# A change to a kernel

A Trainium2 kernel in Tile. Each change is traced through the code before it is run; then its result is given, and at the end why.

## The inputs

From the reference program:

~~~python
D_MODEL = 1024
BATCH = 1
SEQ = 256
DEPTH = 2
D_FF = 2816
NORM_EPS = 1e-5
CONV_W = 3
HEAD_SIZE = 64
N_HEADS = D_MODEL // HEAD_SIZE
D_DECAY_LORA = 64
D_AAA_LORA = 64
D_MV_LORA = 32
D_GATE_LORA = 160
GN_EPS = 64e-5
N_MIX = 6
N_CONV = (DEPTH + 1) // 2
N_RWKV = DEPTH // 2
N_VRES = max(N_RWKV - 1, 0)
kernel_name = "hybrid_shortconv_rwkv7_macaron"
_drawn_inputs = setup_inputs
def setup_inputs(seed: int = 0) -> dict:
    key = jax.random.key(seed)
    ks = iter(jax.random.split(key, 40))
    nrm = lambda shape, scale: jax.random.normal(next(ks), shape, jnp.float32) * scale
    uni = lambda shape, lo, hi: jax.random.uniform(next(ks), shape, jnp.float32, lo, hi)
    D, F, H, N = D_MODEL, D_FF, N_HEADS, HEAD_SIZE
    R = N_RWKV
    return {
        "x": nrm((BATCH, SEQ, D), 1.0),
        "norm_g": 1.0 + nrm((DEPTH, 3, D), 0.02),
        "final_g": 1.0 + nrm((D,), 0.02),
        "ffn_w_gu": nrm((DEPTH, 2, D, 2 * F), D ** -0.5),
        "ffn_w_d": nrm((DEPTH, 2, F, D), F ** -0.5),
        "conv_w_in": nrm((N_CONV, D, 3 * D), D ** -0.5),
        "conv_w": nrm((N_CONV, CONV_W, D), CONV_W ** -0.5),
        "conv_w_out": nrm((N_CONV, D, D), D ** -0.5),
        "rwkv_mu": uni((R, N_MIX, D), 0.0, 1.0),
        "rwkv_w_rkv": nrm((R, 3, D, D), D ** -0.5),
        "rwkv_w0": uni((R, D), -5.0, 1.0),
        "rwkv_w1": nrm((R, D, D_DECAY_LORA), D ** -0.5),
        "rwkv_w2": nrm((R, D_DECAY_LORA, D), 0.1 * D_DECAY_LORA ** -0.5),
        "rwkv_a0": nrm((R, D), 0.1),
        "rwkv_a1": nrm((R, D, D_AAA_LORA), D ** -0.5),
        "rwkv_a2": nrm((R, D_AAA_LORA, D), 0.1 * D_AAA_LORA ** -0.5),
        "rwkv_g1": nrm((R, D, D_GATE_LORA), D ** -0.5),
        "rwkv_g2": nrm((R, D_GATE_LORA, D), D_GATE_LORA ** -0.5),
        "rwkv_k_k": 0.85 + nrm((R, D), 0.02),
        "rwkv_k_a": 1.0 + nrm((R, D), 0.02),
        "rwkv_r_k": nrm((R, H, N), 0.1),
        "rwkv_ln_w": 1.0 + nrm((R, D), 0.02),
        "rwkv_ln_b": nrm((R, D), 0.02),
        "rwkv_w_o": nrm((R, D, D), D ** -0.5),
        "rwkv_v0": 1.0 + nrm((N_VRES, D), 0.1),
        "rwkv_v1": nrm((N_VRES, D, D_MV_LORA), D ** -0.5),
        "rwkv_v2": nrm((N_VRES, D_MV_LORA, D), 0.1 * D_MV_LORA ** -0.5),
    }
def setup_inputs(seed=0):
    import zlib
    import numpy as np
    out = dict(_drawn_inputs(seed))
    spreads = {}
    factors = {'final_g': 21.532,
     'rwkv_w1': 8.0,
     'rwkv_w2': 8.0,
     'rwkv_a0': 2.925,
     'rwkv_a1': 4.096,
     'rwkv_a2': 3.281,
     'rwkv_k_k': 200.0,
     'rwkv_k_a': 6.442,
     'rwkv_ln_w': 58.918,
     'rwkv_ln_b': 61.254}
    for name, (base, spread) in spreads.items():
        noise = np.random.default_rng([zlib.crc32(name.encode()), seed]).standard_normal(out[name].shape)
        drawn = base * np.exp(spread * noise) if base else spread * noise
        out[name] = __import__('jax').numpy.asarray(drawn.astype(out[name].dtype))
    for name, factor in factors.items():
        out[name] = (out[name] * factor).astype(out[name].dtype)
    return out
~~~

## The kernel

This version passes the check below. Parts that the changes do not touch are left out, as marked.

~~~python
from contextlib import ExitStack, contextmanager
import concourse.bass as bass
import concourse.tile as tile
from concourse import mybir
from concourse._compat import with_exitstack
from concourse.masks import make_identity
F32 = mybir.dt.float32
F32R = mybir.dt.float32r
AF = mybir.ActivationFunctionType
ALU = mybir.AluOpType
AX = mybir.AxisListType
T = 256
D = 1024
F = 2816
H = 16
KT = D // 128
FT = F // 128
KAPPA = 0.6065306597126334
class Trunk:
    def __init__(self, ctx, tc, bufs):
        self.tc, self.nc = tc, tc.nc
        nc = tc.nc
        self.const = ctx.enter_context(tc.tile_pool(name="const", bufs=1))
        self.rwp = ctx.enter_context(tc.tile_pool(name="rwp", bufs=1))
# ... lines 25 to 31 stand in the diff
        self.x = self.const.tile([128, 2, D], F32, name="x")
        self.nhalf = self.fixed_cols(8)
        nc.gpsimd.memset(self.nhalf, -0.5)
    def load(self, dst, src):
        return self.tc.keep_in_program_order(self.nc.sync.dma_start(dst, src))
    def fixed_cols(self, n):
        c0 = self.fixed_used
        self.fixed_used += n
        return self.fixed[:, c0:c0 + n]
    @contextmanager
    def wide_weights(self):
        with self.tc.tile_pool(name="wp", bufs=1, reuse_waits="tile") as self.wp:
            yield
    @contextmanager
    def banks(self, **bufs):
        with self.tc.tile_pool(name="ps", bufs=1, space=bass.MemoryType.PSUM, reuse_waits="tile") as ps:
            self.ps, self.bank_bufs = ps, bufs
            yield
    def bank(self, tag, name=None):
        return self.ps.tile([128, 512], F32, tag=tag, name=name or tag, bufs=self.bank_bufs[tag])
    def mm_bank(self, name):
        return self.bank("mm", name)
    def tr_bank(self, name):
        return self.trp.tile([128, 512], F32, tag="tr", name=name, bufs=2)
    def weights(self, src, shape, name):
        nc = self.nc
        raw = self.wp.tile(shape, F32, tag="raw", name="raw_" + name, bufs=self.raw_bufs)
        if isinstance(src, tuple):
            self.load(raw[:, :, 0], src[0])
            self.load(raw[:, :, 1], src[1])
        else:
            self.load(raw, src)
        hi = self.wp.tile(shape, F32R, tag="whi", name="hi_" + name, bufs=self.hi_bufs)
        lo = self.wp.tile(shape, F32R, tag="wlo", name="lo_" + name, bufs=self.lo_bufs)
        nc.scalar.copy(hi, raw)
        nc.vector.tensor_tensor(lo, raw, hi.bitcast(F32), ALU.subtract)
        return hi, lo
    def product(self, out, xh, xl, wh, wl, start, stop):
        mm = self.nc.tensor.matmul
        mm(out, xh, wh, start=start, stop=False)
        mm(out, xh, wl, start=False, stop=False)
        mm(out, xl, wh, start=False, stop=stop)
    def split(self, hi, lo, src):
        self.nc.scalar.copy(hi, src)
        self.nc.vector.tensor_tensor(lo, src, hi.bitcast(F32), ALU.subtract)
    def wide(self, shape, name, tag="xg", bufs=3):
        return self.front.tile(shape, F32, name=name, tag=tag, bufs=bufs)
    def bcast_row(self, row, name):
# ... lines 80 to 115 stand in the diff
        for n in groups:
            ws = [self.weights(w[(k0 + kc * i) * 128:(k0 + kc * i + kc) * 128, :].rearrange("(k p) n -> p k n", p=128),
                               [128, kc, D], "o") for i in range(n)]
            for t in range(2):
                for h in range(2):
                    for i in range(n):
                        wh, wl = ws[i]
                        for j in range(kc):
                            k = k0 + kc * i + j
# ... lines 125 to 140 stand in the diff
            for c in range(FT // 2):
                ps = [self.mm_bank(f"gu{t}") for t in range(2)]
                for kh in range(2):
                    wh, wl = self.weights(tuple(wv[:, 4 * kh:4 * kh + 4, u * F + c * 256:u * F + c * 256 + 256] for u in range(2)),
                                          [128, 4, 2, 256], "gu")
                    for t in range(2):
                        ts = slice(t * 128, t * 128 + 128)
                        for j in range(4):
                            k = 4 * kh + j
                            self.product(ps[t], xh[:, k, ts], xl[:, k, ts],
                                         wh[:, j].rearrange("p u f -> p (u f)"), wl[:, j].rearrange("p u f -> p (u f)"),
                                         k == 0, k == KT - 1)
                pt = self.tr_bank("aT").rearrange("p (j t) -> p j t", j=2)
                for t in range(2):
                    s = pool.tile([128, 256], F32, name="s", tag="s", bufs=2)
                    nc.scalar.activation(s, ps[t][:, 0:256], AF.Silu, scale=rstd[t])
                    a = pool.tile([128, 256], F32, name="a", tag="a", bufs=2)
                    nc.vector.scalar_tensor_tensor(a, ps[t][:, 256:512], rstd[t], s, ALU.mult, ALU.mult)
                    for j in range(2):
# ... lines 160 to 179 stand in the diff
            wv = w_in.rearrange("(k p) f -> p k f", p=128)
            def project(cols, shape):
                ps = [self.mm_bank(f"ci{t}") for t in range(2)]
                for kh in range(2):
                    ks = slice(4 * kh, 4 * kh + 4)
                    src = [wv[:, ks, c0:c0 + n] for c0, n in cols]
                    wh, wl = self.weights(tuple(src) if len(src) > 1 else src[0], shape, "ci")
                    if len(src) > 1:
                        wh = wh.rearrange("p k u f -> p k (u f)")
                        wl = wl.rearrange("p k u f -> p k (u f)")
                    for t in range(2):
                        ts = slice(t * 128, t * 128 + 128)
                        for j in range(4):
                            k = 4 * kh + j
                            self.product(ps[t], xh[:, k, ts], xl[:, k, ts], wh[:, j], wl[:, j], k == 0, k == KT - 1)
                return ps
            for c in range(4):
                ps = project([(D + c * 256, 256), (2 * D + c * 256, 256)], [128, 4, 2, 256])
                pt = self.tr_bank("zT").rearrange("p (j t) -> p j t", j=2)
                for t in range(2):
                    s = pool.tile([128, 256], F32, name="s", tag="s", bufs=2)
                    nc.scalar.activation(s, ps[t][:, 0:256], AF.Copy, scale=rstd[t])
                    z = pool.tile([128, 256], F32, name="z", tag="z", bufs=2)
                    nc.vector.scalar_tensor_tensor(z, ps[t][:, 256:512], rstd[t], s, ALU.mult, ALU.mult)
                    for j in range(2):
                        nc.tensor.transpose(out=pt[:, j, t * 128:t * 128 + 128], in_=z[:, j * 128:(j + 1) * 128],
                                            identity=self.ident)
                for j in range(2):
                    k = 2 * c + j
                    nc.vector.tensor_scalar(cT[:, k], pt[:, j], cw[:, 2, k:k + 1], None, op0=ALU.mult)
                    nc.vector.scalar_tensor_tensor(cT[:, k, 1:], pt[:, j, :T - 1], cw[:, 1, k:k + 1], cT[:, k, 1:],
                                                   ALU.mult, ALU.add)
                    nc.vector.scalar_tensor_tensor(cT[:, k, 2:], pt[:, j, :T - 2], cw[:, 0, k:k + 1], cT[:, k, 2:],
                                                   ALU.mult, ALU.add)
            for c in range(2):
                ps = project([(c * 512, 512)], [128, 4, 512])
                b = pool.tile([128, 2, 512], F32, name="b", tag="b", bufs=2)
                for t in range(2):
                    nc.scalar.activation(b[:, t], ps[t], AF.Copy, scale=rstd[t])
                for i in range(2):
                    pt = self.tr_bank("bT").rearrange("p (j t) -> p j t", j=2)
                    for t in range(2):
                        for j in range(2):
                            jj = 2 * i + j
                            nc.tensor.transpose(out=pt[:, j, t * 128:t * 128 + 128],
                                                in_=b[:, t, jj * 128:jj * 128 + 128], identity=self.ident)
                    ks = slice(4 * c + 2 * i, 4 * c + 2 * i + 2)
# ... lines 227 to 233 stand in the diff
        r0 = 0
        for src in src_list:
            s = src.rearrange("m (k p) -> (m k) p", p=128)
            self.load(v[r0:r0 + s.shape[0]], s)
            r0 += s.shape[0]
        pt = self.tr_bank("cvT")
        nc.tensor.transpose(out=pt[:, :rows], in_=v, identity=self.ident[:rows, :rows])
        vT = self.fixed_cols(rows)
        nc.vector.tensor_copy(vT, pt[:, :rows])
        return vT
    def wkv_constants(self):
        nc = self.nc
        sel = nc.gpsimd.affine_select
        def tri(op):
            m = self.fixed_cols(64)
            nc.gpsimd.memset(m, 1.0)
            for e in range(2):
                r = slice(64 * e, 64 * e + 64)
                sel(out=m[r], in_=m[r], pattern=[[1, 64]], base=0, channel_multiplier=-1, compare_op=op, fill=0.0)
            return m
        self.strict = tri(ALU.is_gt)
        self.incl = tri(ALU.is_ge)
        self.lev = {}
        for l in (1, 2, 4, 8, 16):
            self.lev[l] = m = self.fixed_cols(64)
            nc.gpsimd.memset(m, 0.0)
            for e in range(2):
                r = slice(64 * e, 64 * e + 64)
                v = m[r].rearrange("p (b h r) -> p b h r", h=2, r=l)[:, :, 0]
                nc.gpsimd.memset(v, 1.0)
                nb = 32 // l
                sel(out=v, in_=v, pattern=[[-2 * l, nb], [0, l]], base=-l, channel_multiplier=1,
                    compare_op=ALU.is_ge, fill=0.0)
                sel(out=v, in_=v, pattern=[[2 * l, nb], [0, l]], base=2 * l - 1, channel_multiplier=-1,
                    compare_op=ALU.is_ge, fill=0.0)
                sel(out=m[r], in_=m[r], pattern=[[-1, 64]], base=0, channel_multiplier=1,
                    compare_op=ALU.not_equal, fill=1.0)
        self.cum = self.fixed_cols(128)
        nc.gpsimd.memset(self.cum, 0.0)
        self.ind = self.fixed_cols(2)
        nc.gpsimd.memset(self.ind, 0.0)
        for e in range(2):
            r = slice(64 * e, 64 * e + 64)
            nc.gpsimd.tensor_copy(self.cum[r, r], self.incl[r])
            nc.gpsimd.memset(self.ind[r, e:e + 1], 1.0)
# ... lines 279 to 302 left out
    def wkv_prepare(self, pool, u, par, at, bt, kt, rt):
# ... lines 304 to 306 left out
        for i, pair in enumerate(((at, rt), (bt, kt))):
            pt = self.tr_bank("wT").rearrange("p (i q t) -> p i q t", i=2, q=2)
# ... lines 309 to 338 left out
        src = xr
        for l in (1, 2, 4, 8, 16, 32):
# ... lines 341 to 353 left out
            src = self.bank(f"xr{par}").rearrange("p (q i m) -> p q i m", q=4, i=2)
# ... lines 355 to 360 left out
    def wkv_chunk(self, pool, u, c, first, nxt, pc, y):
# ... lines 362 to 366 left out
        r1 = self.bank("r1").rearrange("p (q m) -> p q m", q=8)
        hy = self.bank("hy").rearrange("p (e q m) -> p e q m", e=2, q=4)
        both = [(p, e, slice(64 * e, 64 * e + 64)) for p in range(2) for e in range(2)]
# ... lines 370 to 372 left out
        nc.scalar.copy(rc, r1[:, 0:2])
        for p, e, re in both:
            nc.tensor.matmul(r1[re, 4 + p], tt[re, c, p], rc[re, p], start=True, stop=True)
        if not first:
            for i, (p, e, re) in enumerate(both):
                nc.tensor.matmul(hy[:, e, p], ar[:, c, p, e, e:e + 2], hvu[:, p, e], start=i == 0, stop=False)
        for e in range(2):
            re = slice(64 * e, 64 * e + 64)
            nc.vector.tensor_copy(hvu[re, :, e], r1[re, 4:6])
        for i, (p, e, re) in enumerate(both):
            nc.tensor.matmul(hy[:, e, p], s3[:, c, p, e], hvu[:, p, e], start=first and i == 0, stop=i == 3)
        for e in range(2):
            re, ro = slice(64 * e, 64 * e + 64), slice(64 - 64 * e, 128 - 64 * e)
            if nxt is not None:
                nc.vector.tensor_tensor(nxt[re, :, e], hy[re, e, 0:2], pc[re].unsqueeze(2).broadcast_to([64, 2, 64]),
                                        ALU.mult)
            nc.scalar.copy(self.tokens(y, c, e), hy[ro, e, 0:2])
    def narrow(self, src, shape, name, i):
        nc = self.nc
        raw = self.rwp.tile(shape, F32, tag="raw", name="raw_" + name, bufs=2)
        self.load(raw, src)
        lo = self.rwp.tile(shape, F32R, tag="wlo", name="lo_" + name, bufs=2)
        hi = self.rwp.tile(shape, F32R, tag="whi", name="hi_" + name, bufs=3)
# ... lines 396 to 405 stand in the diff
            gT = cp.tile([128, 2, T], F32, name="gT")
            lora = []
            for n in "wa":
                lT = cp.tile([65, T], F32, name=n + "T")
                nc.vector.memset(lT[64:65], 1.0)
                o = cp.tile([65, D], F32, name=n + "2")
                lora.append((lT, o))
            krv = {}
            def project(q, n, bank):
                wv = prm["w_rkv"]["rkv".index(n)].rearrange("(k p) f -> p k f", p=128)
                ps = self.bank(bank).rearrange("p (t n) -> p t n", t=2)
                xh, xl = xs[n]
                for k0 in (0, 4):
                    wh, wl = self.narrow(wv[:, k0:k0 + 4, q * 256:q * 256 + 256], [128, 4, 256], n, k0 // 4)
                    for t in range(2):
                        ts = slice(t * 128, t * 128 + 128)
                        for k in range(k0, k0 + 4):
                            self.product(ps[:, t], xh[:, k, ts], xl[:, k, ts], wh[:, k - k0], wl[:, k - k0],
                                         k == 0 and t == 0, k == KT - 1 and t == 1)
# ... lines 425 to 451 stand in the diff
            ts = slice(t * 128, t * 128 + 128)
            nc.vector.tensor_tensor(xx[:, :, ts], hT[:, :, ts], h0[:, :, ts], ALU.subtract)
        def mix(i, k0, n):
            m = pool.tile([128, n, T], F32, name="xs", bufs=3)
            for k in range(k0, k0 + n):
                nc.vector.scalar_tensor_tensor(m[:, k - k0], xx[:, k], mu[:, i, k:k + 1], h0[:, k],
                                               ALU.mult, ALU.add)
            return m
        def mix_split(i, n):
# ... lines 461 to 467 stand in the diff
            ps = [self.mm_bank("l") for _ in outs]
            for k0 in range(0, KT, 2):
                m = mix(i, k0, 2)
                for j in range(2):
                    c0 = 0
                    for z, o in zip(ps, outs):
                        wd = o.shape[0]
                        nc.tensor.matmul(z[:wd, 0:T], ws[:, k0 + j, c0:c0 + wd], m[:, j], start=k0 + j == 0,
# ... lines 476 to 499 stand in the diff
        s4 = lambda name, b=2: pool.tile([128, 4], F32, name=name, bufs=b)
        rows, us, o = {}, [], {}
        def row_tile(q, names):
            tl = self.wide([128, len(names), 256], "rows")
            for i, n in enumerate(names):
                self.load(tl[:, i], prm[n][q * 256:q * 256 + 256].partition_broadcast(128))
                rows[q, n] = tl[:, i]
        def start(n):
            q, t = divmod(n, 2)
            ts, cs = slice(t * 128, t * 128 + 128), slice(q * 256, q * 256 + 256)
            if t == 0:
                row_tile(q, ("k_k", "k_a", "r_k"))
                row_tile(q, ("ln_w", "ln_b"))
            u = dict(ar=self.ar[n % 3], bon=s4("bon", 4), hvu=[])
            us.append(u)
            u["s3"] = pool.tile([128, 2, 2, 2, 2, 64], F32, name="s3", bufs=3)
            k, r, v = (krv[q, i][:, t] for i in "krv")
            P, iP, PP, kk, b, am = (T2(i) for i in ("P", "iP", "PP", "kk", "b", "am"))
            sa = pool.tile([128, 2, 256], F32, name="sa")
            z = self.tr_bank("z").rearrange("p (i n) -> p i n", i=2)
            for i, (lT, w2) in enumerate(lora):
                nc.tensor.matmul(z[:, i], lT[:, ts], w2[:, cs], start=True, stop=True)
            nc.scalar.activation(sa, z, AF.Tanh, scale=0.5)
            nc.vector.tensor_scalar(sa, sa, 0.5, 0.5, op0=ALU.mult, op1=ALU.add)
            s, a = sa[:, 0], sa[:, 1]
            cp = self.tr_bank("cum")
# ... lines 526 to 529 left out
            tt(PP, cp[:, 0:256], s, ALU.subtract)
            nc.scalar.activation(P, cp[:, 0:256], AF.Exp, scale=-KAPPA)
            nc.scalar.activation(iP, cp[:, 0:256], AF.Exp, scale=KAPPA)
# ... lines 533 to 537 left out
            ss, rn = s4("ss4"), s4("rn4")
# ... lines 539 to 543 left out
            nc.vector.scalar_tensor_tensor(am, a, 1.0, rows[q, "k_a"], ALU.subtract, ALU.mult)
# ... lines 545 to 550 left out
            nc.gpsimd.tensor_tensor(am, am, rows[q, "r_k"], ALU.mult)
            nc.vector.tensor_reduce(u["bon"], hd(am), AX.X, ALU.add)
            for c in range(2):
                h = pool.tile([128, 2, 2, 64], F32, name="hvu", bufs=6)
                for e in range(2):
                    nc.scalar.copy(h[64 - 64 * e:128 - 64 * e, :, e], self.tokens(v, c, e))
                u["hvu"].append(h)
            self.wkv_prepare(pool, u, n % 2, PP, b, iP, P)
        def chain(n):
            u = us[n]
            u["y"] = T2("y", 2)
            for c in range(2):
                nxt = u["hvu"][1] if c == 0 else us[n + 1]["hvu"][0] if n % 2 == 0 else None
                self.wkv_chunk(pool, u, c, n % 2 == 0 and c == 0, nxt, u["pc"].rearrange("p (q c) -> p q c", q=2)[:, :, c],
                               u["y"])
        def finish(n):
            q, t = divmod(n, 2)
            ts, cs = slice(t * 128, t * 128 + 128), slice(q * 256, q * 256 + 256)
            u, v, y = us[n], krv[q, "v"][:, t], us[n]["y"]
            s1, s2, rn = s4("s1"), s4("s2"), s4("rn4")
            bv = T2("bv")
            nc.vector.tensor_reduce(s1, hd(y), AX.X, ALU.add)
            nc.vector.tensor_scalar(s1, s1, 1.0 / 64, None, op0=ALU.mult)
            tt(hd(y), hd(y), bc(s1), ALU.subtract)
            nc.scalar.activation(bv, y, AF.Square)
            nc.vector.tensor_reduce(s2, hd(bv), AX.X, ALU.add)
            nc.vector.tensor_scalar(s2, s2, 1.0 / 64, 64e-5, op0=ALU.mult, op1=ALU.add)
            nc.gpsimd.tensor_tensor(rn, s2, self.nhalf[:, 0:4], ALU.pow)
            tt(hd(y), hd(y), bc(rn), ALU.mult)
            tt(y, y, rows[q, "ln_w"], ALU.mult)
            nc.gpsimd.tensor_tensor(hd(bv), hd(v), bc(u["bon"]), ALU.mult)
            nc.gpsimd.tensor_tensor(bv, bv, rows[q, "ln_b"], ALU.add)
# ... lines 583 to 589 stand in the diff
            pt = self.tr_bank("oT").rearrange("p (k t) -> p k t", k=4)[:, 0:2]
# ... lines 591 to 613 stand in the diff
                    start(n + 2)
                finish(n)
            for f in fill[n]:
                if isinstance(f, tuple):
# ... lines 618 to 641 stand in the diff
def kernel(**inputs):
    import numpy as np
    import concourse.bacc as bacc
    from concourse.bass_utils import run_bass_kernel_spmd
    nc = bacc.Bacc("TRN2", target_bir_lowering=False, num_devices=1)
    arrays, args = {}, []
    for name in _INS:
        a = np.ascontiguousarray(inputs[name])
        arrays[f"in_{name}_dram"] = a
        args.append(nc.dram_tensor(f"in_{name}_dram", a.shape, mybir.dt.from_np(a.dtype), kind="ExternalInput").ap())
    args.append(nc.dram_tensor("out_0_dram", (1, T, D), F32, kind="ExternalOutput").ap())
    with tile.TileContext(nc, schedule_with_timeline_sim=True) as tc:
        trunk_kernel(tc, *args)
    r = run_bass_kernel_spmd(nc, [arrays], core_ids=[0])
    return r.results[0]["out_0_dram"]
~~~

## The check

Each version is built for the chip and then run in the instruction-level simulator with its race detector on. The run must end, and the outputs must be finite and agree with the reference within bounds. A version can fail by a data race, a semaphore race, a deadlock, NaN or inf, wrong values, a read of memory that it has not written, or a refusal by the build. The simulator fills memory that was never written with NaN and refuses most reads of bytes that still belong to an earlier tile. Tile gives a tile its slot at its first write; tiles of one tag take their slots in the order in which the code first writes them, while other ready work may be reordered; a deadlock over slots is found when the kernel is built.

## Change 1, to the kernel above

~~~diff
--- before.py
+++ after.py
@@ -25,7 +25,7 @@
         self.front = ctx.enter_context(tc.tile_pool(name="front", bufs=1))
         self.trp = ctx.enter_context(tc.tile_pool(name="trp", bufs=2, space=bass.MemoryType.PSUM))
         self.raw_bufs, self.hi_bufs, self.lo_bufs = bufs
-        self.fixed = self.const.tile([128, 812], F32, name="fixed")
+        self.fixed = self.const.tile([128, 786], F32, name="fixed")
         self.fixed_used = 0
         self.ident = self.fixed_cols(128)
         make_identity(nc, self.ident)
@@ -80,36 +80,79 @@
         g = self.wide([128, D], name, "g", 2)
         self.load(g, row.partition_broadcast(128))
         return g
-    def rstd_of(self, t):
+    def halves(self, t):
         nc, pool = self.nc, self.front
         junk = self.wide([128, D], "junk")
-        ss = pool.tile([128, 1], F32, name="ss", tag="ss", bufs=2)
-        nc.scalar.activation(junk, self.x[:, t], AF.Square, accum_out=ss)
-        ms = pool.tile([128, 1], F32, name="ms", tag="ms", bufs=2)
-        nc.vector.tensor_scalar(ms, ss, 1.0 / D, 1e-5, op0=ALU.mult, op1=ALU.add)
-        rs = pool.tile([128, 1], F32, name="rs", tag="rs", bufs=4)
-        nc.gpsimd.tensor_tensor(rs, ms, self.nhalf[:, 0:1], ALU.pow)
-        return rs
-    def norm_T(self, g):
-        nc = self.nc
+        ss = pool.tile([128, 2], F32, name="ss", tag="ss", bufs=2)
+        def half(h):
+            hs = slice(h * 512, h * 512 + 512)
+            nc.scalar.activation(junk[:, hs], self.x[:, t, hs], AF.Square, accum_out=ss[:, h:h + 1])
+        def rstd():
+            ms = pool.tile([128, 1], F32, name="ms", tag="ms", bufs=2)
+            nc.vector.tensor_tensor(ms, ss[:, 0:1], ss[:, 1:2], ALU.add)
+            nc.vector.tensor_scalar(ms, ms, 1.0 / D, 1e-5, op0=ALU.mult, op1=ALU.add)
+            rs = pool.tile([128, 1], F32, name="rs", tag="rs", bufs=4)
+            nc.gpsimd.tensor_tensor(rs, ms, self.nhalf[:, 0:1], ALU.pow)
+            return rs
+        return half, rstd
+    def norm_T(self, g_row):
+        nc = self.nc
+        g = self.bcast_row(g_row, "g")
         xh = self.front.tile([128, KT, T], F32R, name="xh")
         xl = self.front.tile([128, KT, T], F32R, name="xl")
-        rstd = []
-        for t in range(2):
-            xg = self.wide([128, D], "xg")
-            for h in range(2):
-                hs = slice(h * 512, h * 512 + 512)
-                nc.vector.tensor_tensor(xg[:, hs], self.x[:, t, hs], g[:, hs], ALU.mult)
-                pt = self.tr_bank(f"xT{t}{h}")
-                for j in range(4):
-                    nc.tensor.transpose(out=pt[:, j * 128:(j + 1) * 128],
-                                        in_=xg[:, h * 512 + j * 128:h * 512 + (j + 1) * 128],
-                                        identity=self.ident)
-                ks, ts = slice(4 * h, 4 * h + 4), slice(t * 128, t * 128 + 128)
-                self.split(xh[:, ks, ts], xl[:, ks, ts], pt.rearrange("p (k t) -> p k t", k=4))
-            rstd.append(self.rstd_of(t))
-        return xh, xl, rstd
-    def project_out(self, ah, al, kt, w, alpha, groups, kc=2):
+        rstd, now = [], {}
+        def step(t, h):
+            if h == 0:
+                now["xg"] = self.wide([128, D], "xg")
+                now["sq"] = self.halves(t)
+            xg, (half, rs) = now["xg"], now["sq"]
+            hs = slice(h * 512, h * 512 + 512)
+            nc.vector.tensor_tensor(xg[:, hs], self.x[:, t, hs], g[:, hs], ALU.mult)
+            pt = self.tr_bank(f"xT{t}{h}")
+            for j in range(4):
+                nc.tensor.transpose(out=pt[:, j * 128:(j + 1) * 128],
+                                    in_=xg[:, h * 512 + j * 128:h * 512 + (j + 1) * 128], identity=self.ident)
+            ks, ts = slice(4 * h, 4 * h + 4), slice(t * 128, t * 128 + 128)
+            self.split(xh[:, ks, ts], xl[:, ks, ts], pt.rearrange("p (k t) -> p k t", k=4))
+            half(h)
+            if h == 1:
+                rstd.append(rs())
+        return step, (xh, xl, rstd)
+    def norm_out(self, g_row, out):
+        nc = self.nc
+        g = self.bcast_row(g_row, "g")
+        now = {}
+        def step(t, h):
+            if h == 0:
+                now["sq"] = self.halves(t)
+            half, rstd = now["sq"]
+            half(h)
+            if h == 1:
+                rs = rstd()
+                y = self.wide([128, D], "y")
+                for i in range(2):
+                    hs = slice(i * 512, i * 512 + 512)
+                    nc.vector.scalar_tensor_tensor(y[:, hs], self.x[:, t, hs], rs, g[:, hs], ALU.mult, ALU.mult)
+                    nc.sync.dma_start(out[0, t * 128:t * 128 + 128, hs], y[:, hs])
+        return step, None
+    def norm_rows(self, g_row):
+        nc = self.nc
+        g = self.bcast_row(g_row, "g")
+        now, xn = {}, []
+        def step(t, h):
+            if h == 0:
+                now["sq"] = self.halves(t)
+            half, rstd = now["sq"]
+            half(h)
+            if h == 1:
+                rs = rstd()
+                y = self.wide([128, D], "xn")
+                for i in range(2):
+                    hs = slice(i * 512, i * 512 + 512)
+                    nc.vector.scalar_tensor_tensor(y[:, hs], self.x[:, t, hs], rs, g[:, hs], ALU.mult, ALU.mult)
+                xn.append(y)
+        return step, xn
+    def project_out(self, ah, al, kt, w, alpha, groups, step, kc=2):
         nc = self.nc
         acc = [[self.mm_bank(f"acc{t}{h}") for h in range(2)] for t in range(2)]
         k0 = 0
@@ -125,16 +168,15 @@
                             ts, hs = slice(t * 128, t * 128 + 128), slice(h * 512, h * 512 + 512)
                             self.product(acc[t][h], ah[:, k, ts], al[:, k, ts], wh[:, j, hs], wl[:, j, hs],
                                          k == 0, k == kt - 1)
+                    if k0 + kc * n == kt:
+                        xs = self.x[:, t, hs]
+                        nc.vector.scalar_tensor_tensor(xs, acc[t][h], alpha, xs, ALU.mult, ALU.add)
+                        step(t, h)
             k0 += kc * n
-        for t in range(2):
-            for h in range(2):
-                xs = self.x[:, t, h * 512:h * 512 + 512]
-                nc.vector.scalar_tensor_tensor(xs, acc[t][h], alpha, xs, ALU.mult, ALU.add)
-    def ffn(self, g_row, w_gu, w_d):
+    def ffn(self, normed, w_gu, w_d, follow):
         nc, tc = self.nc, self.tc
         with tc.tile_pool(name="ffn", bufs=1, reuse_waits="tile") as pool, self.banks(mm=6):
-            g = self.bcast_row(g_row, "g")
-            xh, xl, rstd = self.norm_T(g)
+            xh, xl, rstd = normed
             ah = pool.tile([128, FT, T], F32R, name="ah")
             al = pool.tile([128, FT, T], F32R, name="al")
             wv = w_gu.rearrange("(k p) f -> p k f", p=128)
@@ -160,20 +202,13 @@
                         nc.tensor.transpose(out=pt[:, j, t * 128:t * 128 + 128], in_=a[:, j * 128:(j + 1) * 128],
                                             identity=self.ident)
                 self.split(ah[:, 2 * c:2 * c + 2], al[:, 2 * c:2 * c + 2], pt)
-            self.project_out(ah, al, FT, w_d, 0.5, [1, 2, 2, 2, 2, 2])
-    def final(self, g_row, out):
-        nc, tc = self.nc, self.tc
-        g = self.bcast_row(g_row, "gf")
-        for t in range(2):
-            rs = self.rstd_of(t)
-            y = self.wide([128, D], "y")
-            nc.vector.scalar_tensor_tensor(y, self.x[:, t], rs, g, ALU.mult, ALU.mult)
-            nc.sync.dma_start(out[0, t * 128:t * 128 + 128, :], y)
-    def conv(self, g_row, w_in, cw, w_out):
+            step, out = follow()
+            self.project_out(ah, al, FT, w_d, 0.5, [1, 2, 2, 2, 2, 2], step)
+        return out
+    def conv(self, normed, w_in, cw, w_out, follow):
         nc, tc = self.nc, self.tc
         with tc.tile_pool(name="conv", bufs=1, reuse_waits="tile") as pool, self.banks(mm=6):
-            g = self.bcast_row(g_row, "g")
-            xh, xl, rstd = self.norm_T(g)
+            xh, xl, rstd = normed
             uh = pool.tile([128, KT, T], F32R, name="uh")
             ul = pool.tile([128, KT, T], F32R, name="ul")
             cT = pool.tile([128, KT, T], F32, name="cT")
@@ -227,7 +262,9 @@
                     u = pool.tile([128, 2, T], F32, name="u", tag="u", bufs=2)
                     nc.vector.tensor_tensor(u, pt, cT[:, ks], ALU.mult)
                     self.split(uh[:, ks], ul[:, ks], u)
-            self.project_out(uh, ul, KT, w_out, 1.0, [1, 1, 1, 1])
+            step, out = follow()
+            self.project_out(uh, ul, KT, w_out, 1.0, [1, 1, 1, 1], step)
+        return out
     def channel_vectors(self, rows, src_list):
         nc = self.nc
         v = self.const.tile([rows, 128], F32, name="cvec")
@@ -396,10 +433,21 @@
         nc.scalar.copy(hi, raw)
         (nc.gpsimd if i % 2 else nc.vector).tensor_tensor(lo, raw, hi.bitcast(F32), ALU.subtract)
         return hi, lo
-    def rwkv(self, g_row, mu, prm):
+    def mixed_lora(self, mu, w1, a1):
+        nc = self.nc
+        w = self.rwp.tile([128, KT, 128], F32, tag="raw", name="wa1", bufs=2)
+        for i, src in enumerate((w1, a1)):
+            self.load(w[:, :, 64 * i:64 * i + 64], src.rearrange("(k p) n -> p k n", p=128))
+        prev = self.rwp.tile([128, KT, 128], F32, tag="whi", name="wprev", bufs=3)
+        here = self.rwp.tile([128, KT, 128], F32, tag="wlo", name="where", bufs=2)
+        for i in range(2):
+            for k in range(KT):
+                cs = slice(64 * i, 64 * i + 64)
+                nc.gpsimd.tensor_scalar(prev[:, k, cs], w[:, k, cs], mu[:, 3 + i, k:k + 1], None, op0=ALU.mult)
+        nc.gpsimd.tensor_tensor(here, w, prev, ALU.subtract)
+        return here, prev
+    def rwkv(self, xn, mu, wa1, prm, follow):
         nc, tc = self.nc, self.tc
-        self.wkv_constants()
-        g = self.bcast_row(g_row, "g")
         with tc.tile_pool(name="rwkv", bufs=1, reuse_waits="tile") as cp:
             xs = {n: [cp.tile([128, KT, T], F32R, name=f"x{n}{p}") for p in "hl"] for n in "rv"}
             xs["k"] = [self.front.tile([128, KT, T], F32R, name="x" + p) for p in "hl"]
@@ -425,27 +473,32 @@
                 krv[q, n] = cp.tile([128, 2, 256], F32, name="p" + n, bufs=3 if n == "v" else 2)
                 nc.scalar.copy(krv[q, n], ps)
             with tc.tile_pool(name="rwkvA", bufs=1, reuse_waits="tile") as pool, self.banks(mm=6):
-                self.rwkv_inputs(pool, g, mu, prm, xs, lora, gT, project)
+                self.rwkv_inputs(pool, xn, mu, wa1, prm, xs, lora, gT, project)
                 self.wkv_static(cp)
             with tc.tile_pool(name="rwkvB", bufs=1, reuse_waits="tile") as pool, \
                     self.banks(G=1, xr0=1, xr1=1, r1=1, hy=1, pj=1):
-                self.rwkv_heads(pool, prm, krv, lora, gT, project)
-    def rwkv_inputs(self, pool, g, mu, prm, xs, lora, gT, project):
+                out = self.rwkv_heads(pool, prm, krv, lora, gT, project, follow)
+        return out
+    def rwkv_inputs(self, pool, xn, mu, wa1, prm, xs, lora, gT, project):
         nc = self.nc
         hT = pool.tile([128, KT, T + 1], F32, name="hT")
         nc.vector.memset(hT[:, :, 0:1], 0.0)
+        wa = self.mm_bank("wa")
         for t in range(2):
-            rs = self.rstd_of(t)
-            xg = self.wide([128, D], "xn")
             for h in range(2):
-                hs = slice(h * 512, h * 512 + 512)
-                nc.vector.scalar_tensor_tensor(xg[:, hs], self.x[:, t, hs], rs, g[:, hs], ALU.mult, ALU.mult)
                 pt = self.tr_bank("hT")
                 for j in range(4):
                     nc.tensor.transpose(out=pt[:, j * 128:(j + 1) * 128],
-                                        in_=xg[:, h * 512 + j * 128:h * 512 + (j + 1) * 128], identity=self.ident)
+                                        in_=xn[t][:, h * 512 + j * 128:h * 512 + (j + 1) * 128], identity=self.ident)
                 nc.scalar.copy(hT[:, 4 * h:4 * h + 4, 1 + t * 128:129 + t * 128],
                                pt.rearrange("p (k t) -> p k t", k=4))
+            for i, w in enumerate(wa1):
+                for k in range(KT):
+                    t0 = t * 128 + 1 - i
+                    nc.tensor.matmul(wa[:, t * 128:t * 128 + 128], w[:, k], hT[:, k, t0:t0 + 128],
+                                     start=i + k == 0, stop=i == 1 and k == KT - 1)
+        nc.scalar.activation(lora[0][0][0:64], wa[0:64, 0:T], AF.Tanh)
+        nc.scalar.copy(lora[1][0][0:64], wa[64:128, 0:T])
         h0 = hT[:, :, 1:T + 1]
         xx = pool.tile([128, KT, T], F32, name="xx")
         for t in range(2):
@@ -461,7 +514,7 @@
             xh, xl = xs[n]
             for k0 in range(0, KT, 2):
                 self.split(xh[:, k0:k0 + 2], xl[:, k0:k0 + 2], mix(i, k0, 2))
-        def lora_in(i, w, outs, func):
+        def lora_in(i, w, outs):
             n = w.shape[1]
             ws = pool.tile([128, KT, n], F32, name=f"l{i}")
             self.load(ws, w.rearrange("(k p) n -> p k n", p=128))
@@ -476,24 +529,27 @@
                                          stop=k0 + j == KT - 1)
                         c0 += wd
             for z, o in zip(ps, outs):
-                nc.scalar.activation(o, z[:o.shape[0], 0:T], func)
+                nc.scalar.activation(o, z[:o.shape[0], 0:T], AF.Tanh, scale=0.5)
+                nc.vector.tensor_scalar(o, o, 0.5, 0.5, op0=ALU.mult, op1=ALU.add)
         mix_split(1, "k")
         project(0, "k", "mm")
-        for i, n, func in ((0, "w", AF.Tanh), (1, "a", AF.Copy)):
-            lora_in(3 + i, prm[n + "1"], [lora[i][0][0:64]], func)
+        for i, n in enumerate("wa"):
             self.load(lora[i][1][0:64], prm[n + "2"])
             self.load(lora[i][1][64:65], prm[n + "0"])
         mix_split(0, "r")
         project(0, "r", "mm")
         mix_split(2, "v")
         project(0, "v", "mm")
-        lora_in(5, prm["g1"], [gT[:, 0], gT[0:32, 1]], AF.Sigmoid)
-    def rwkv_heads(self, pool, prm, krv, lora, gT, project):
+        lora_in(5, prm["g1"], [gT[:, 0], gT[0:32, 1]])
+        for j in range(1, 4):
+            nc.gpsimd.tensor_copy(gT[32 * j:32 * j + 32, 1], gT[0:32, 1])
+    def rwkv_heads(self, pool, prm, krv, lora, gT, project, follow):
         nc = self.nc
         tt = nc.vector.tensor_tensor
-        g2 = self.wide([128, D], "g2a", "g", 2), self.wide([128, D], "g2b", "g", 2)
+        g2 = self.wide([128, D], "g2a", "g", 2), pool.tile([128, 256], F32, name="g2b")
         self.load(g2[0], prm["g2"][0:128])
-        self.load(g2[1][0:32], prm["g2"][128:160])
+        for j in range(4):
+            self.load(g2[1][32 * j:32 * j + 32], prm["g2"][128:160, 256 * j:256 * j + 256])
         hd = lambda z: z.rearrange("p (h j) -> p h j", j=64)
         bc = lambda z: z.unsqueeze(2).broadcast_to([128, 4, 64])
         T2 = lambda name, b=1: pool.tile([128, 256], F32, name=name, bufs=b)
@@ -583,7 +639,8 @@
             tt(y, y, bv, ALU.add)
             gp = self.tr_bank("g")[:, 0:256]
             nc.tensor.matmul(gp, gT[:, 0, ts], g2[0][:, cs], start=True, stop=False)
-            nc.tensor.matmul(gp, gT[0:32, 1, ts], g2[1][0:32, cs], start=False, stop=True)
+            qs = slice(32 * q, 32 * q + 32)
+            nc.tensor.matmul(gp, gT[qs, 1, ts], g2[1][qs], start=False, stop=True)
             tt(y, y, gp, ALU.mult)
             if t == 0:
                 o[q] = [pool.tile([128, 2, T], F32R, name="o" + p, bufs=2) for p in "hl"]
@@ -591,23 +648,29 @@
             for j in range(2):
                 nc.tensor.transpose(out=pt[:, j], in_=y[:, j * 128:(j + 1) * 128], identity=self.ident)
             self.split(o[q][0][:, :, ts], o[q][1][:, :, ts], pt)
-        def out_quarter(q):
+        def out_part(q, banks=("pj",), step=None):
             wv = prm["w_o"].rearrange("(k p) n -> p k n", p=128)
             oh, ol = o[q]
-            for h in range(2):
-                hs = slice(h * 512, h * 512 + 512)
-                wh, wl = self.narrow(wv[:, 2 * q:2 * q + 2, hs], [128, 2, 512], "o", h)
-                for t in range(2):
-                    ts = slice(t * 128, t * 128 + 128)
-                    ps = self.bank("pj")
+            ws = [self.narrow(wv[:, 2 * q:2 * q + 2, h * 512:h * 512 + 512], [128, 2, 512], "o", h) for h in range(2)]
+            for t in range(2):
+                ts = slice(t * 128, t * 128 + 128)
+                for h in range(2):
+                    hs = slice(h * 512, h * 512 + 512)
+                    ps = self.bank(banks[h % len(banks)])
                     for j in range(2):
-                        self.product(ps, oh[:, j, ts], ol[:, j, ts], wh[:, j], wl[:, j], j == 0, j == 1)
+                        self.product(ps, oh[:, j, ts], ol[:, j, ts], ws[h][0][:, j], ws[h][1][:, j], j == 0, j == 1)
                     tt(self.x[:, t, hs], self.x[:, t, hs], ps, ALU.add)
+                    if step:
+                        step(t, h)
+                yield
+        def out_quarter(q, banks=("pj",)):
+            for _ in out_part(q, banks):
+                pass
         fill = {-1: [(1, i) for i in "krv"], 0: [(2, "k")], 1: [(2, "r"), (2, "v")], 2: [(3, "k")], 3: [(3, "r"), (3, "v")],
-                4: [0], 5: [], 6: [1], 7: [2, 3]}
+                4: [0], 5: [], 6: [1]}
         start(0)
         start(1)
-        for n in range(-1, 8):
+        for n in range(-1, 7):
             if n >= 0:
                 chain(n)
                 if n < 6:
@@ -618,24 +681,42 @@
                     project(*f, "pj")
                 else:
                     out_quarter(f)
+        chain(7)
+        out_quarter(2, ("pj", "G"))
+        step, out = follow()
+        last = out_part(3, ("pj", "G"), step)
+        next(last)
+        finish(7)
+        next(last)
+        return out
 @with_exitstack
 def trunk_kernel(ctx: ExitStack, tc: tile.TileContext, x, norm_g, final_g, ffn_w_gu, ffn_w_d, conv_w_in, conv_w,
                  conv_w_out, mu, w_rkv, w0, w1, w2, a0, a1, a2, g1, g2, k_k, k_a, r_k, ln_w, ln_b, w_o, out):
     k = Trunk(ctx, tc, (3, 3, 2))
+    T_ = lambda i, j: lambda: k.norm_T(norm_g[i, j])
     for t in range(2):
-        tc.nc.sync.dma_start(k.x[:, t], x[0, t * 128:t * 128 + 128, :])
+        for h in range(2):
+            hs = slice(h * 512, h * 512 + 512)
+            k.load(k.x[:, t, hs], x[0, t * 128:t * 128 + 128, hs])
+        if t == 0:
+            step, n = T_(0, 0)()
+    for t in range(2):
+        for h in range(2):
+            step(t, h)
     with k.wide_weights():
-        k.ffn(norm_g[0, 0], ffn_w_gu[0, 0], ffn_w_d[0, 0])
+        n = k.ffn(n, ffn_w_gu[0, 0], ffn_w_d[0, 0], T_(0, 1))
+        k.wkv_constants()
         cv = k.channel_vectors(72, [mu[0], conv_w[0]]).rearrange("p (m k) -> p m k", k=KT)
-        k.conv(norm_g[0, 1], conv_w_in[0], cv[:, 6:9], conv_w_out[0])
-        k.ffn(norm_g[0, 2], ffn_w_gu[0, 1], ffn_w_d[0, 1])
-        k.ffn(norm_g[1, 0], ffn_w_gu[1, 0], ffn_w_d[1, 0])
-    k.rwkv(norm_g[1, 1], cv[:, 0:6], dict(
-        w_rkv=w_rkv[0], w0=w0, w1=w1[0], w2=w2[0], a0=a0, a1=a1[0], a2=a2[0], g1=g1[0], g2=g2[0],
-        k_k=k_k[0], k_a=k_a[0], r_k=r_k[0].rearrange("h j -> (h j)"), ln_w=ln_w[0], ln_b=ln_b[0], w_o=w_o[0]))
+        n = k.conv(n, conv_w_in[0], cv[:, 6:9], conv_w_out[0], T_(0, 2))
+        wa1 = k.mixed_lora(cv, w1[0], a1[0])
+        n = k.ffn(n, ffn_w_gu[0, 1], ffn_w_d[0, 1], T_(1, 0))
+        n = k.ffn(n, ffn_w_gu[1, 0], ffn_w_d[1, 0], lambda: k.norm_rows(norm_g[1, 1]))
+    n = k.rwkv(n, cv[:, 0:6], wa1, dict(
+        w_rkv=w_rkv[0], w0=w0, w2=w2[0], a0=a0, a2=a2[0], g1=g1[0], g2=g2[0],
+        k_k=k_k[0], k_a=k_a[0], r_k=r_k[0].rearrange("h j -> (h j)"), ln_w=ln_w[0], ln_b=ln_b[0], w_o=w_o[0]),
+        T_(1, 2))
     with k.wide_weights():
-        k.ffn(norm_g[1, 2], ffn_w_gu[1, 1], ffn_w_d[1, 1])
-    k.final(final_g, out)
+        k.ffn(n, ffn_w_gu[1, 1], ffn_w_d[1, 1], lambda: k.norm_out(final_g, out))
 _INS = ['x', 'norm_g', 'final_g', 'ffn_w_gu', 'ffn_w_d', 'conv_w_in', 'conv_w', 'conv_w_out', 'rwkv_mu', 'rwkv_w_rkv',
         'rwkv_w0', 'rwkv_w1', 'rwkv_w2', 'rwkv_a0', 'rwkv_a1', 'rwkv_a2', 'rwkv_g1', 'rwkv_g2', 'rwkv_k_k', 'rwkv_k_a',
         'rwkv_r_k', 'rwkv_ln_w', 'rwkv_ln_b', 'rwkv_w_o']
~~~

### Trace

1. Hunks in order.
- `fixed` shrinks from 812 to 786 columns.
- `rstd_of` becomes `halves` (`ss` is [128,2]). `norm_T`, `norm_out` and `norm_rows` return a `step(t, h)` plus a result. They touch tags "xg" (3), "g" (2), "ss", "ms", "rs" and the front tiles `xh`/`xl`.
- `project_out` evacuates `acc[t][h]` inside its last group and calls `step`.
- `ffn` and `conv` take `normed` and `follow`. `final` goes.
- `mixed_lora` is new, using rwp tags raw, whi and wlo.
- `rwkv_inputs` gains a bank `wa` and reads `xn`. `lora_in` makes its sigmoid from tanh.
- `gT[0:32, 1]` is copied to three more quadrants. `g2b` becomes a [128,256] tile in rwkvB.
- `out_part` is a generator over banks "pj" and "G". The tail after `chain(7)` is reordered.
- `trunk_kernel` is rewired.

2. Does 786 hold every `fixed_cols` call? The printed calls are ident 128, nhalf 8, strict 64, incl 64, five levels 320, cum 128, ind 2 and channel vectors 72. The sum is 786 exactly. Lines 279 to 302 are left out, and any call there is unseen. On the printed lines the count fits.

3. Is `ss` whole before use? `half(0)` writes `ss[:, 0:1]` and `half(1)` writes `ss[:, 1:2]`. `rs()` runs only under `if h == 1`, after `half(h)`. The two halves of `junk` are disjoint. The sum is then scaled by 1/D as before.

4. `project_out` last group. For FT=22 the groups [1,2,2,2,2,2] with kc=2 give k0=18 and 18+4=22 on the last trip. For conv, k0=6 and 6+2=8. The condition fires once for each (t, h), after the `i` and `j` loops, so `hs` still names that h. Product k=kt-1 carries `stop`. `self.x[:, t, hs]` is updated and only then read by `step`, a dependency Tile tracks.

5. Can the new `xh` collide with the old one? It has one slot in `front`, but its first write is the split in `step(0,0)`. Every reader of the old `xh`, its own split apart, is a gate/up or `project` matmul issued earlier, so the release does not depend on later code. In rwkv, `xs["k"]` shares the names `xh`/`xl`, and its last reader is `(3, "k")` in `fill[2]`. The new writes come after `chain(7)`. No cycle.

6. Tag "xg", three slots. `norm_rows` first-writes junk0, xn0, junk1, xn1; xn1 takes junk0's slot. `xn` is read by the hT transposes, before `row_tile` wants slots. At the tail B3 (ln_w, ln_b of q=3) is live until `finish(7)`. `next(last)` runs t=0 and needs xg0 and junk0, whose slots come from A3 and B2. A3 is last read in `start(7)` and B2 in `finish(5)`. After `finish(7)`, xg1 and junk1 follow. Nothing before `finish(7)` needs a third slot.

7. Tag "g", two slots. The row of `norm_rows`, then `g2a`, then the row for `T_(1, 2)`, which takes the `norm_rows` slot, long idle. `g2a` is still needed by `finish(7)` and keeps the other. The last `norm_out` row follows `g2a`'s release. Loads kept in program order do not wait on later work here.

8. `mixed_lora`. `wa1`, `wprev` and `where` are [128,8,128], 4 KiB, the size of `narrow`'s [128,4,256]. Both loads fill columns 0:64 and 64:128. The `prev` loop covers 2 x 8 pieces, and `mu[:, 3 + i]` uses rows 3 and 4 of `cv`, as the removed `lora_in(3 + i, ...)` did. `cv` exists by then. The algebra (w - mu w) h0 + mu w h_prev equals w (h0 + mu (h_prev - h0)). GpSimd operands are all in SBUF.

9. Bank `wa`. At t=0, i=0 reads hT columns 1..128 and i=1 reads 0..127, with column 0 memset. At t=1 the ranges are 129..256 and 128..255. All are written by the copies above. Each group has 16 matmuls, starting at `i + k == 0`. The second start clears the bank's bits but not its data, as the Trainium skill's PSUM page states. The t=0 group is already closed, so its columns survive. Tanh reads rows 0:64 and the a-copy reads rows 64:128, matching the column layout. The copy moves partitions 64 to 0, as the `hvu` copy also shifts halves on ScalarE. Tag mm has six banks, and `wa`, the three `project` calls and the `lora_in` pair need six.

10. Gate. 0.5 tanh(z/2) + 0.5 is the sigmoid. Who writes `gT[32:128, 1]`? Three GpSimd copies from `gT[0:32, 1]`, which VectorE finished, so this is a tracked cross-engine dependency; the Pool copies never read one another's output. `g2[1]` gets column quarter j of rows 128:160 at partitions 32j, so `g2[1][qs]` holds quarter q in 256 columns. The width matches `gp`. Does a Pool copy accept different start partitions? The GPSIMD page describes each core working on its own sixteen and does not forbid the shift explicitly; this stays a residual doubt.

11. The matmul at `qs`. Operand starts are 0, 32, 64 and 96, both alike, with K=32. The Trainium skill's TensorE page gives 0/32/64/96 as legal starts. Could the pair collide as different row tiles in one bank? The first matmul spans all 128 rows, so the two share rows of the array instead of sitting in disjoint row tiles. That page also says matmuls start and end in program order. A collision is not indicated.

12. `out_part`. For q=2, `o[2]` is complete at `finish(5)`. For q=3, t=0 needs only columns 0:128 of `o[3]`, written by `finish(6)`; t=1 is taken after `finish(7)`. The generator yields after each t, so two `next` calls suffice. Two `narrow` calls use two lo slots, two raw and two of three hi. Quarter 3's pair waits for quarter 2's readers, which precede it. "G" has one buffer; whatever use it has in `wkv_prepare` ended with `start(7)`.

13. `o` slots. `finish(6)` writes `o[3]` into `o[1]`'s slot, while `out_quarter(1)` comes after it in the code. Those matmuls are ready without `finish(6)`: their weights use rwp and "pj", which `finish` does not hold. They can be scheduled ahead. The same holds for `o[2]` with `out_quarter(0)`.

14. Space. rwkvB grows by 1 KiB for `g2b`, and `fixed` gives back 104 bytes. The rwkv total cannot be formed, as `wkv_static` and `wkv_prepare` are left out.

15. Start and end. `x` loads go out for both halves, with `norm_T` creating `g` between; `step` follows all loads. `norm_out` writes `out` in four disjoint pieces covering 256 x 1024. `wkv_constants` now runs before rwkv, still ahead of its readers.

16. No fault was found. The riskiest new access is `gT[qs, 1, ts]` for q=3; the line closing it is `nc.gpsimd.tensor_copy(gT[32 * j:32 * j + 32, 1], gT[0:32, 1])`. Remaining doubt is a build refusal, over space or the partition-96 operand. The forecast is a pass.

Verdict before the run: it passes the check (chance of passing: 77 in 100).

### Result

The version passed the check.

## Why change 1 passed

A near version deadlocked:

~~~text
DeadlockException: Deadlock detected!
Tile g_7847 (needed by I-7848, InstDMACopy from kernel.py::36) is waiting for a slot of tag 'g' (without tag= or offset=, a tile's tag is its name) of pool 'front' (bufs=2); all of that tag's slots are held by g2a_5133, g2b_5134.
If the tiles on a line above must be live at the same time, raise bufs= for their tag or give some of them another tag.
  line 730, in kernel: with tile.TileContext(nc, schedule_with_timeline_sim=True) as tc:
~~~

From that version to this one:

~~~diff
--- before.py
+++ after.py
@@ -26,5 +26,5 @@
         self.trp = ctx.enter_context(tc.tile_pool(name="trp", bufs=2, space=bass.MemoryType.PSUM))
         self.raw_bufs, self.hi_bufs, self.lo_bufs = bufs
-        self.fixed = self.const.tile([128, 812], F32, name="fixed")
+        self.fixed = self.const.tile([128, 786], F32, name="fixed")
         self.fixed_used = 0
         self.ident = self.fixed_cols(128)
@@ -542,10 +542,13 @@
         project(0, "v", "mm")
         lora_in(5, prm["g1"], [gT[:, 0], gT[0:32, 1]])
+        for j in range(1, 4):
+            nc.gpsimd.tensor_copy(gT[32 * j:32 * j + 32, 1], gT[0:32, 1])
     def rwkv_heads(self, pool, prm, krv, lora, gT, project, follow):
         nc = self.nc
         tt = nc.vector.tensor_tensor
-        g2 = self.wide([128, D], "g2a", "g", 2), self.wide([128, D], "g2b", "g", 2)
+        g2 = self.wide([128, D], "g2a", "g", 2), pool.tile([128, 256], F32, name="g2b")
         self.load(g2[0], prm["g2"][0:128])
-        self.load(g2[1][0:32], prm["g2"][128:160])
+        for j in range(4):
+            self.load(g2[1][32 * j:32 * j + 32], prm["g2"][128:160, 256 * j:256 * j + 256])
         hd = lambda z: z.rearrange("p (h j) -> p h j", j=64)
         bc = lambda z: z.unsqueeze(2).broadcast_to([128, 4, 64])
@@ -637,5 +640,6 @@
             gp = self.tr_bank("g")[:, 0:256]
             nc.tensor.matmul(gp, gT[:, 0, ts], g2[0][:, cs], start=True, stop=False)
-            nc.tensor.matmul(gp, gT[0:32, 1, ts], g2[1][0:32, cs], start=False, stop=True)
+            qs = slice(32 * q, 32 * q + 32)
+            nc.tensor.matmul(gp, gT[qs, 1, ts], g2[1][qs], start=False, stop=True)
             tt(y, y, gp, ALU.mult)
             if t == 0:
~~~

The tightest place is tag "g" of pool front, with two slots. At the tail, `step, out = follow()` runs `norm_T`, whose `bcast_row` needs a "g" slot, and `next(last)` calls `step` before `finish(7)`. But `finish(7)` still reads `g2[0]`.

In the near version `g2b` had tag "g" too. Its message shows both slots held by `g2a_5133` and `g2b_5134`, with `g_7847` waiting. Their last readers are the gate matmuls of `finish(7)`. That work likely could not overtake: it takes `tr_bank("g")` after the `xT` banks that `step` takes, tiles of one tag are first written in code order, and those transposes need `xg`, which needs the waiting row. The message names the slots, not this second half.

Here `pool.tile([128, 256], F32, name="g2b")` moves `g2b` to rwkvB. The other slot was held by the `norm_rows` row, read before `rwkv_inputs`, so the new row takes it. The rule, slots filled in first-write order, is stated with the check.

The original kernel also held both `g2` tiles in tag "g", but its next `bcast_row` followed all of `rwkv`.

The narrow tile stays right because `gT` is copied to each quadrant and both operands use `qs`.

The trace in hindsight. Step 7 decided it: `g2a` keeps one slot until `finish(7)` and the row for `T_(1, 2)` takes the other. Step 16 ranks `gT[qs, 1, ts]` as riskiest instead, although the near run shows the "g" slots were the tight place; its reasons still cover them in step 7.

Recounted: 786 columns, 22 = 11 weight pieces (1+2+2+2+2+2) of kc=2, 104 bytes returned, 16 matmuls per `wa` group.

Step 2 rested on left-out lines for further `fixed_cols` calls, step 12 for the use of "G", and step 14 for the space total. The result settles that the build accepts the space, the shifted Pool copies and the partition-96 operand, and that values agree. A chip run is not run.

To carry over. When a follow-on stage is started before the last consumer of the previous one, count per tag which tiles that consumer still reads, and check that the new stage's first tiles fit in the remaining slots.
